# One hybrid layer: two gated FFNs around a gated linear-attention mixer

A Trainium2 kernel in Tile, and a series of changes to it. Each change is traced through the code, then its result is given.

The kernel keeps the activations `h` in SBUF and runs a gated feed-forward block, a mixer of twelve recurrent heads, a second feed-forward block and a final norm. The large weights stream in by DMA through `rawp`, are split by the Scalar and Vector engines into a high and a low part in `whp` and `wlp`, and feed three matmuls per product into three `mm` PSUM banks. Each mixer head projects `q`, `k`, `g`, its values and its gates, builds decay levels in `chain`, and leaves the rest to a generator `scan`, whose pieces `advance()` issues between the projections of later heads and inside `outpass`. `scan` uses three `sc` and two `o` banks, updates the states, and writes `oh`/`ol` pairs that four `outpass` calls multiply by the output weights. Semaphores are generated from the tile accesses, and a tile whose tag has no free slot waits at its first write until an earlier holder's last access is done.

## The inputs

The reference program's inputs, by name, type and shape:

~~~text
x_prompt: float32 [1, 256, 2048]
x_sample: float32 [8, 8, 2048]
state_hgrn: float32 [1, 8, 8, 128, 128]
state_gla: float32 [1, 8, 4, 128, 256]
meta_tokens: float32 [16, 2048]
lb_logits: float32 [2, 1024]
ffn1_norm: float32 [1, 2048]
w_ffn1_in: float32 [1, 2048, 11264]
w_ffn1_out: float32 [1, 5632, 2048]
mix_norm: float32 [1, 2048]
w_in: float32 [1, 2048, 7184]
w_alpha_up: float32 [1, 16, 512]
b_alpha: float32 [1, 512]
gnorm_a: float32 [1, 1024]
gnorm_b: float32 [1, 1024]
w_out: float32 [1, 2048, 2048]
ffn2_norm: float32 [1, 2048]
w_ffn2_in: float32 [1, 2048, 11264]
w_ffn2_out: float32 [1, 5632, 2048]
final_norm: float32 [2048]
~~~

## The kernel

This version passes the check below.

~~~python
from contextlib import ExitStack
import concourse.bass as bass
import concourse.tile as tile
from concourse import mybir
F32 = mybir.dt.float32
F32R = mybir.dt.float32r
AF = mybir.ActivationFunctionType
ALU = mybir.AluOpType
AX = mybir.AxisListType
PSUM = bass.MemoryType.PSUM
P = 128
D = 2048
KT = D // P
SEQ = 256
NB = 8
NS = 64
META = 16
NO = SEQ + NS
NT = NO + META
FF = 5632
FT = FF // P
FG = 4
FPG = FT // FG
HA = 8
HB = 4
EPS = 1e-6
QSCALE = 128 ** -0.5
GATE_TEMP = 16.0
LEVELS = (1, 2, 4, 8, 16)
UNIT = 1024
HEADS = [("a", 0), ("a", 1), ("b", 0), ("b", 1), ("b", 2), ("b", 3),
         ("a", 2), ("a", 3), ("a", 4), ("a", 5), ("a", 6), ("a", 7)]
def head_ktiles(kind, i):
    return [i] if kind == "a" else [HA + 2 * i, HA + 2 * i + 1]
WOUT_ORDER = [k for hd in HEADS for k in head_ktiles(*hd)]
PASSES = [WOUT_ORDER[4 * i:4 * i + 4] for i in range(4)]
C_ID = 0
C_MASK = 128
C_SEL = C_MASK + 192
C_NEGK = C_SEL + 32
C_NEGV = C_NEGK + 1
C_SEQ = C_NEGV + 1
C_ALL = C_SEQ + 4
V_N1, V_NM, V_N2, V_NF = 0, 16, 32, 48
V_GA = 64
V_GB = 72
V_LB = 80
V_BA = 96
V_ALL = 100
def hybrid_step(tc, xT, w1i, w1o, win, wal, wup, wou, w2i, w2o, vec, cst_in, s0a, s0b,
                y, spa, spb, ssa, ssb):
    nc = tc.nc
    ctx = ExitStack()
    with ctx:
        cst = ctx.enter_context(tc.tile_pool(name="cst", bufs=1))
        rawp = ctx.enter_context(tc.tile_pool(name="rawp", bufs=3))
        whp = ctx.enter_context(tc.tile_pool(name="whp", bufs=3))
        wlp = ctx.enter_context(tc.tile_pool(name="wlp", bufs=3))
        tmp = ctx.enter_context(tc.tile_pool(name="tmp", bufs=2))
        psm = ctx.enter_context(tc.tile_pool(name="psm", bufs=1, space=PSUM))
        h = cst.tile([P, KT, NT], F32, name="h")
        uh = cst.tile([P, KT, NT], F32R, name="uh")
        ul = cst.tile([P, KT, NT], F32R, name="ul")
        v = cst.tile([P, V_ALL], F32, name="v")
        con = cst.tile([P, C_ALL], F32, name="con")
        ones = cst.tile([P, 3, P], F32, name="ones")
        eps = cst.tile([P, 1], F32, name="eps")
        R = cst.tile([P, NT], F32, name="R")
        acc = cst.tile([P, NT], F32, name="acc")
        nc.sync.dma_start(v, vec)
        for k in range(KT):
            nc.sync.dma_start(h[:, k], xT[:, k])
        nc.gpsimd.memset(ones[:, 0], 1.0 / D)
        nc.gpsimd.memset(ones[:, 1], 1.0 / 128)
        nc.gpsimd.memset(ones[:, 2], 1.0 / 256)
        nc.gpsimd.memset(eps, EPS)
        def bank(tag, name, bufs):
            return psm.tile([P, 512], F32, tag=tag, name=name, bufs=bufs)
        def mmbank(name):
            return bank("mm", name, 3)
        def stage(src, cols, name):
            r = rawp.tile([P, UNIT], F32, tag="raw", name="r" + name)
            nc.sync.dma_start(r[:, :cols], src)
            a = whp.tile([P, UNIT], F32R, tag="wh", name="a" + name)
            nc.scalar.copy(a[:, :cols], r[:, :cols])
            b = wlp.tile([P, UNIT], F32R, tag="wl", name="b" + name)
            nc.vector.tensor_tensor(out=b[:, :cols], in0=r[:, :cols], in1=a[:, :cols].bitcast(F32),
                                    op=ALU.subtract)
            return a, b
        def mm3(ps, units, xs):
            n = len(xs)
            k = 0
            for a, b, j0, kt in units:
                for j in range(j0, j0 + kt):
                    s = slice(j * P, (j + 1) * P)
                    xh, xl = xs[k]
                    nc.tensor.matmul(ps, a[:, s], xh, start=(k == 0), stop=False)
                    nc.tensor.matmul(ps, a[:, s], xl, start=False, stop=False)
                    nc.tensor.matmul(ps, b[:, s], xh, start=False, stop=(k == n - 1))
                    k += 1
            assert k == n
        def proj(src, n, name):
            units = [(*stage(src[:, q * UNIT:(q + 1) * UNIT], UNIT, f"{name}_{q}"), 0, 8) for q in range(2)]
            ps = mmbank("p" + name)[:, :n]
            mm3(ps, units, [(uh[:, k, :n], ul[:, k, :n]) for k in range(KT)])
            return ps
        def split(dst_h, dst_l, src):
            nc.scalar.copy(dst_h, src)
            nc.vector.tensor_tensor(out=dst_l, in0=src, in1=dst_h.bitcast(F32), op=ALU.subtract)
        def sumsq(k, n):
            sq = tmp.tile([P, NT], F32, tag="t0", name="sq")
            nc.scalar.activation(sq[:, :n], h[:, k, :n], AF.Square)
            if k == 0:
                nc.vector.tensor_copy(acc[:, :n], sq[:, :n])
            else:
                nc.vector.tensor_tensor(out=acc[:, :n], in0=acc[:, :n], in1=sq[:, :n], op=ALU.add)
        def normsplit(k, n, voff):
            u = tmp.tile([P, NT], F32, tag="t1", name="u")
            nc.vector.tensor_scalar(u[:, :n], h[:, k, :n], v[:, voff + k:voff + k + 1], None, op0=ALU.mult)
            split(uh[:, k, :n], ul[:, k, :n], u[:, :n])
        def rsq(dst, src, n):
            t = tmp.tile([P, NT], F32, tag="t2", name="lnv")
            nc.scalar.activation(t[:, :n], src, AF.Ln, bias=eps)
            nc.scalar.activation(dst, t[:, :n], AF.Exp, scale=-0.5)
        def rstd(n):
            ps = mmbank("pr")[:, :n]
            nc.tensor.matmul(ps, ones[:, 0], acc[:, :n], start=True, stop=True)
            rsq(R[:, :n], ps, n)
        def ffn(tagn, wi, wo, n, after):
            with tc.tile_pool(name="hid" + tagn, bufs=2) as hidp:
                hid = {}
                def gin(g):
                    hh = hidp.tile([P, FPG, n], F32R, tag="hh", name="hh")
                    hl = hidp.tile([P, FPG, n], F32R, tag="hl", name="hl")
                    hid[g] = (hh, hl)
                    for j in range(FPG):
                        m = (g * FPG + j) * 2
                        pg = proj(wi[m], n, f"{tagn}g{m}")
                        pu = proj(wi[m + 1], n, f"{tagn}u{m}")
                        gs = tmp.tile([P, NT], F32, tag="t0", name="gs")[:, :n]
                        sg = tmp.tile([P, NT], F32, tag="t1", name="sg")[:, :n]
                        us = tmp.tile([P, NT], F32, tag="t2", name="us")[:, :n]
                        nc.vector.tensor_tensor(out=gs, in0=pg, in1=R[:, :n], op=ALU.mult)
                        nc.scalar.activation(sg, gs, AF.Sigmoid)
                        nc.vector.tensor_tensor(out=us, in0=pu, in1=R[:, :n], op=ALU.mult)
                        nc.vector.tensor_tensor(out=gs, in0=gs, in1=sg, op=ALU.mult)
                        nc.vector.tensor_tensor(out=us, in0=us, in1=gs, op=ALU.mult)
                        split(hh[:, j], hl[:, j], us)
                def gout(g):
                    hh, hl = hid[g]
                    for m in range(KT):
                        src = wo[g * KT + m]
                        units = [(*stage(src[:, :768], 768, f"{tagn}o{g}_{m}a"), 0, 6),
                                 (*stage(src[:, 768:], 640, f"{tagn}o{g}_{m}b"), 0, 5)]
                        ps = mmbank("po")[:, :n]
                        mm3(ps, units, [(hh[:, j], hl[:, j]) for j in range(FPG)])
                        nc.vector.scalar_tensor_tensor(out=h[:, m, :n], in0=ps, scalar=0.5, in1=h[:, m, :n],
                                                       op0=ALU.mult, op1=ALU.add)
                        if g == FG - 1:
                            after(m)
                for g in range(FG):
                    gin(g)
                    if g:
                        gout(g - 1)
                gout(FG - 1)
        def enter(voff, n):
            def f(k):
                normsplit(k, n, voff)
                sumsq(k, n)
            return f
        e1 = enter(V_N1, NT)
        for k in range(KT):
            e1(k)
        rstd(NT)
        nc.sync.dma_start(con, cst_in)
        ffn("f1", w1i, w1o, NT, enter(V_NM, NT))
        rstd(NT)
        with ExitStack() as mx:
            one = mx.enter_context(tc.tile_pool(name="mone", bufs=1))
            two = mx.enter_context(tc.tile_pool(name="mtwo", bufs=2))
            ident = con[:, C_ID:C_ID + P]
            lbt = one.tile([P, 5, HA], F32, name="lbt")
            l0 = v[:, V_LB:V_LB + HA]
            l1 = v[:, V_LB + HA:V_LB + 2 * HA]
            mxl, e0, e1_, lb, om = (lbt[:, i] for i in range(5))
            nc.vector.tensor_tensor(out=mxl, in0=l0, in1=l1, op=ALU.max)
            nc.vector.tensor_tensor(out=e0, in0=l0, in1=mxl, op=ALU.subtract)
            nc.vector.tensor_tensor(out=e1_, in0=l1, in1=mxl, op=ALU.subtract)
            nc.scalar.activation(e0, e0, AF.Exp)
            nc.scalar.activation(e1_, e1_, AF.Exp)
            nc.vector.tensor_tensor(out=e1_, in0=e0, in1=e1_, op=ALU.add)
            nc.vector.reciprocal(e1_, e1_)
            nc.vector.tensor_tensor(out=lb, in0=e0, in1=e1_, op=ALU.mult)
            nc.vector.tensor_scalar(om, lb, -1.0, 1.0, op0=ALU.mult, op1=ALU.add)
            at = [one.tile([P, 2, P], F32, name=f"at{i}") for i in range(2)]
            ats = [one.tile([NS, NS], F32, name=f"ats{i}") for i in range(2)]
            for t in at + ats:
                nc.gpsimd.memset(t, 0.0)
            wup_sb = one.tile([32, 512], F32, name="wup_sb")
            nc.sync.dma_start(wup_sb[0:16], wup)
            nc.sync.dma_start(wup_sb[16:32], wup)
            wal_r = rawp.tile([P, UNIT], F32, tag="raw", name="wal_r")[:, :256].rearrange("p (k c) -> p k c", k=KT)
            nc.sync.dma_start(wal_r, wal)
            wal_s = whp.tile([P, UNIT], F32R, tag="wh", name="wal_s")[:, :512].rearrange("p (k c) -> p k c", k=KT)
            nc.scalar.copy(wal_s[:, :, 0:16], wal_r)
            nc.vector.tensor_tensor(out=wal_s[:, :, 16:32], in0=wal_r, in1=wal_s[:, :, 0:16].bitcast(F32),
                                    op=ALU.subtract)
            pal = mmbank("pal")[0:32, :NT]
            for k in range(KT):
                nc.tensor.matmul(pal, wal_s[:, k], uh[:, k], start=(k == 0), stop=False)
                nc.tensor.matmul(pal, wal_s[:, k], ul[:, k], start=False, stop=(k == KT - 1))
            al = one.tile([32, NT], F32, name="al")
            nc.vector.tensor_tensor(out=al, in0=pal, in1=R[0:32], op=ALU.mult)
            def scbank(name):
                return bank("sc", name, 3)
            def chain(hd, q, k, g):
                def lev(name, n):
                    return one.tile([P, n], F32, tag=name, name=name,
                                    bufs=2 if name in ("Q128", "T8", "T128") else 1)
                q1 = lev("Q1", NO)
                nc.vector.tensor_tensor(out=q1, in0=q, in1=g[:, :NO], op=ALU.mult)
                Q = {0: q, 1: q1}
                K = {0: k, 1: k}
                T = {1: g}
                b = 1
                while b < 128:
                    nq = NO if b < 8 else SEQ
                    nk = NT if b < 16 else SEQ
                    qn = lev(f"Q{2 * b}", nq)
                    kn = lev(f"K{2 * b}", nk)
                    def halves(a, n, b=b):
                        w = a[:, :n].rearrange("p (c s t) -> p c s t", s=2, t=b)
                        return w[:, :, 0], w[:, :, 1]
                    ql, qr = halves(Q[b], nq)
                    dl, dr = halves(qn, nq)
                    Tb = T[b].rearrange("p (c s) -> p c s", s=2)
                    tl, tr = Tb[:, :, 0], Tb[:, :, 1]
                    cq, ck = nq // (2 * b), nk // (2 * b)
                    nc.vector.tensor_tensor(out=dr, in0=qr, op=ALU.mult,
                                            in1=tl[:, :cq].unsqueeze(2).broadcast_to([P, cq, b]))
                    nc.vector.tensor_copy(dl, ql)
                    kl, kr = halves(K[b], nk)
                    dl, dr = halves(kn, nk)
                    nc.vector.tensor_tensor(out=dl, in0=kl, op=ALU.mult,
                                            in1=tr[:, :ck].unsqueeze(2).broadcast_to([P, ck, b]))
                    nc.vector.tensor_copy(dr, kr)
                    nt = (NT if b < 4 else (NT if b == 4 else SEQ)) // (2 * b)
                    tn = lev(f"T{2 * b}", nt if nt % 2 == 0 else nt + 1)
                    nc.vector.tensor_tensor(out=tn[:, :nt], in0=tl[:, :nt], in1=tr[:, :nt], op=ALU.mult)
                    T[2 * b] = tn
                    Q[2 * b] = qn
                    K[2 * b] = kn
                    b *= 2
                return Q, K, T
            def scan(n, hd, Q, K, T, vs, gates, otiles):
                kind, hi = hd
                ndv = len(vs)
                dv = P * ndv
                A1 = scbank("A1")
                A2 = scbank("A2")
                lv = (0,) + LEVELS
                for i, b in enumerate(lv):
                    for c in range(2):
                        for g in range(4):
                            s = slice(128 * c + 32 * g, 128 * c + 32 * g + 32)
                            nc.tensor.matmul(A1[32 * g:32 * g + 32, 192 * c + 32 * i:192 * c + 32 * i + 32],
                                             K[b][:, s], Q[b][:, s], start=True, stop=True)
                for i, b in enumerate(lv[:4]):
                    for g in range(2):
                        s = slice(SEQ + 32 * g, SEQ + 32 * g + 32)
                        nc.tensor.matmul(A1[32 * g:32 * g + 32, 384 + 32 * i:384 + 32 * i + 32],
                                         K[b][:, s], Q[b][:, s], start=True, stop=True)
                for c in range(2):
                    for o in (0, 64):
                        ks = slice(128 * c + o, 128 * c + o + 32)
                        qs = slice(128 * c + o + 32, 128 * c + o + 64)
                        nc.tensor.matmul(A2[o:o + 32, 32 * c:32 * c + 32], K[32][:, ks], Q[32][:, qs],
                                         start=True, stop=True)
                for c in range(2):
                    nc.tensor.matmul(A2[0:64, 64 + 64 * c:128 + 64 * c], K[64][:, 128 * c:128 * c + 64],
                                     Q[64][:, 128 * c + 64:128 * c + 128], start=True, stop=True)
                A = at[n % 2]
                As = ats[n % 2]
                am = two.tile([P, 512], F32, tag="am", name="am", bufs=1)
                mk = con[:, C_MASK:C_MASK + 192]
                nc.vector.tensor_tensor(out=am[:, :384].rearrange("p (c m) -> p c m", c=2), op=ALU.mult,
                                        in0=A1[:, :384].rearrange("p (c m) -> p c m", c=2),
                                        in1=mk.unsqueeze(1).broadcast_to([P, 2, 192]))
                nc.vector.tensor_tensor(out=am[0:64, 384:], in0=A1[0:64, 384:], in1=mk[0:64, :128], op=ALU.mult)
                ac = two.tile([P, 2, 32], F32, tag="ac", name="ac", bufs=1)
                nc.vector.tensor_reduce(out=ac, in_=am[:, :384].rearrange("p (c l t) -> p c t l", c=2, l=6),
                                        axis=AX.X, op=ALU.add)
                for g in range(4):
                    r = slice(32 * g, 32 * g + 32)
                    nc.vector.tensor_copy(A[r, :, r], ac[r])
                for g in range(2):
                    r = slice(32 * g, 32 * g + 32)
                    nc.vector.tensor_reduce(out=As[r, r], in_=am[r, 384:].rearrange("p (l t) -> p t l", l=4),
                                            axis=AX.X, op=ALU.add)
                nc.scalar.copy(A[0:32, :, 32:64], A2[0:32, 0:64].rearrange("p (c t) -> p c t", c=2))
                nc.scalar.copy(A[64:96, :, 96:128], A2[64:96, 0:64].rearrange("p (c t) -> p c t", c=2))
                nc.scalar.copy(A[0:64, :, 64:128], A2[0:64, 64:192].rearrange("p (c t) -> p c t", c=2))
                yield
                ktok = two.tile([P, 3, P], F32, tag="ktok", name="ktok", bufs=1)
                vtok = two.tile([P, 3, 256], F32, tag="vtok", name="vtok", bufs=1)
                def totok(dst, srcs):
                    tp = scbank("tp")
                    for i, sr in enumerate(srcs):
                        w = sr.shape[-1]
                        nc.tensor.transpose(tp[:w, i * P:i * P + P], sr, ident)
                    nc.scalar.copy(dst[:, 0:2], tp[:, 0:256].rearrange("p (c k) -> p c k", c=2))
                    nc.scalar.copy(dst[0:80, 2], tp[0:80, 256:384])
                totok(ktok, [K[128][:, 0:128], K[128][:, 128:256], K[16][:, SEQ:NT]])
                for d in range(ndv):
                    totok(vtok[:, :, d * P:d * P + P], [vs[d][:, 0:128], vs[d][:, 128:256], vs[d][:, SEQ:NT]])
                def stacked(src, neg, tag):
                    rp = two.tile([P, 2, 4, 32], F32, tag="rp", name="rp", bufs=1)
                    nc.scalar.copy(rp, src[:, SEQ:NO].rearrange("p (w t) -> p w t", w=2).unsqueeze(2)
                                   .broadcast_to([P, 2, 4, 32]))
                    tp = scbank("tq")
                    for w in range(2):
                        nc.tensor.transpose(tp[:, w * P:w * P + P], rp[:, w].rearrange("p r t -> p (r t)"), ident)
                    hi_ = two.tile([P, 256], F32R, tag="hi_", name="hi_", bufs=1)
                    nc.scalar.copy(hi_, tp[:, :256])
                    o = two.tile([P, 256], F32R, tag=tag, name=tag, bufs=1)
                    nc.vector.scalar_tensor_tensor(out=o, in0=hi_.bitcast(F32), scalar=con[:, neg:neg + 1],
                                                   in1=tp[:, :256], op0=ALU.mult, op1=ALU.add)
                    return o
                kst = stacked(K[8], C_NEGK, "kst")
                vex = {}
                for d in range(ndv):
                    vst = stacked(vs[d], C_NEGV, "vst")
                    for w in range(2):
                        vx = two.tile([P, 4, P], F32R, tag="vx", name="vx", bufs=4)
                        for j in range(4):
                            nc.vector.tensor_scalar(vx[:, j], vst[:, w * P:w * P + P].bitcast(F32),
                                                    con[:, C_SEQ + j:C_SEQ + j + 1], None, op0=ALU.mult)
                        vex[w, d] = vx
                s0 = []
                if kind == "a":
                    st = two.tile([P, NB, P], F32, tag="s0", name="s0", bufs=3)
                    nc.sync.dma_start(st, s0a[hi])
                    s0 = [st[:, 0:4], st[:, 4:8]]
                else:
                    for w in range(2):
                        st = two.tile([P, 4, 256], F32, tag="s0", name="s0", bufs=3)
                        nc.sync.dma_start(st, s0b[hi, w])
                        s0.append(st)
                X = scbank("X")
                for w in range(2):
                    for g in range(4):
                        nc.tensor.matmul(X[32 * g:32 * g + 32, w * dv:w * dv + dv],
                                         Q[8][:, SEQ + 32 * w:SEQ + 32 * w + 32], s0[w][:, g], start=True, stop=True)
                xs = two.tile([P, 512], F32, tag="am", name="xs", bufs=1)
                nc.scalar.copy(xs[:, :2 * dv], X[:, :2 * dv])
                S = []
                for c, kk, vv in ((0, ktok[64:80, 2], vtok[64:80, 2, :dv]),
                                  (1, ktok[:, 0], vtok[:, 0, :dv]), (2, ktok[:, 1], vtok[:, 1, :dv])):
                    kv = scbank("kv")[:, :dv]
                    nc.tensor.matmul(kv, kk, vv, start=True, stop=True)
                    sn = two.tile([P, 256], F32, tag=f"S{c}", name=f"S{c}", bufs=1)[:, :dv]
                    if c == 0:
                        nc.scalar.copy(sn, kv)
                    else:
                        nc.vector.scalar_tensor_tensor(out=sn, in0=S[-1], scalar=T[128][:, c - 1:c], in1=kv,
                                                       op0=ALU.mult, op1=ALU.add)
                    S.append(sn)
                nc.sync.dma_start((spa if kind == "a" else spb)[:, hi], S[2])
                yield
                op = []
                for d in range(ndv):
                    o = bank("o", "o", 2)[:, :NO]
                    dd = slice(d * P, d * P + P)
                    for c in range(2):
                        r = slice(128 * c, 128 * c + 128)
                        nc.tensor.matmul(o[:, r], vtok[:, c, dd], A[:, c], start=True, stop=False)
                        nc.tensor.matmul(o[:, r], S[c][:, dd], Q[128][:, r], start=False, stop=True)
                    nc.tensor.matmul(o[:, SEQ:NO], vtok[0:64, 2, dd], As, start=True, stop=False)
                    for w in range(2):
                        nc.tensor.matmul(o[:, SEQ + 32 * w:SEQ + 32 * w + 32], xs[:, w * dv + d * P:w * dv + d * P + P],
                                         con[:, C_SEL:C_SEL + 32], start=False, stop=(w == 1))
                    op.append(o)
                sqs = []
                for d in range(ndv):
                    sq = tmp.tile([P, NO], F32, tag="osq", name="osq")
                    nc.scalar.activation(sq, op[d], AF.Square)
                    sqs.append(sq)
                for w in range(2):
                    for d in range(ndv):
                        pp = scbank("pp")
                        nc.tensor.matmul(pp, kst[:, w * P:w * P + P], vex[w, d].rearrange("p j v -> p (j v)"),
                                         start=True, stop=True)
                        for j in range(4):
                            sl = s0[w][:, j, d * P:d * P + P]
                            nc.vector.scalar_tensor_tensor(out=sl, in0=sl,
                                                           scalar=T[8][:, 32 + 4 * w + j:33 + 4 * w + j],
                                                           in1=pp[:, j * P:j * P + P], op0=ALU.mult, op1=ALU.add)
                if kind == "a":
                    nc.sync.dma_start(ssa[hi], st)
                else:
                    for w in range(2):
                        nc.sync.dma_start(ssb[hi, w], s0[w])
                yield
                pms = scbank("pms")[:, :NO]
                for d in range(ndv):
                    nc.tensor.matmul(pms, ones[:, ndv], sqs[d], start=(d == 0), stop=(d == ndv - 1))
                rs = tmp.tile([P, NT], F32, tag="t1", name="rs")[:, :NO]
                rsq(rs, pms, NO)
                for d in range(ndv):
                    on = tmp.tile([P, NT], F32, tag="t0", name="on")[:, :NO]
                    nc.vector.tensor_tensor(out=on, in0=op[d], in1=rs, op=ALU.mult)
                    kt = head_ktiles(kind, hi)[d]
                    nc.vector.scalar_tensor_tensor(out=on, in0=on, scalar=v[:, V_GA + kt:V_GA + kt + 1], in1=gates[d],
                                                   op0=ALU.mult, op1=ALU.mult)
                    oh, ol = otiles[d]
                    split(oh, ol, on)
                yield
            queue = []
            def advance():
                for _ in range(2 if len(queue) > 1 else 1):
                    if queue:
                        try:
                            next(queue[0])
                        except StopIteration:
                            queue.pop(0)
            mt = [0]
            def mtile(n, name):
                ps = proj(win[mt[0]], n, name)
                mt[0] += 1
                return ps
            otile = {}
            def gate(name):
                ps = mtile(NO, name)
                gs = tmp.tile([P, NT], F32, tag="t0", name="gsx")[:, :NO]
                sg = tmp.tile([P, NT], F32, tag="t1", name="sgx")[:, :NO]
                nc.vector.tensor_tensor(out=gs, in0=ps, in1=R[:, :NO], op=ALU.mult)
                nc.scalar.activation(sg, gs, AF.Sigmoid)
                return gs, sg
            def vtile(name, i):
                ps = mtile(NT, name)
                t = two.tile([P, NT], F32, tag=f"v{i}", name="vt", bufs=1)
                nc.vector.tensor_tensor(out=t, in0=ps, in1=R, op=ALU.mult)
                return t
            def gatetile(name, i):
                gs, sg = gate(name)
                t = two.tile([P, NO], F32, tag=f"g{i}", name="gt", bufs=2)
                nc.vector.tensor_tensor(out=t, in0=gs, in1=sg, op=ALU.mult)
                return t
            def head(n, hd):
                kind, hi = hd
                nm = f"{kind}{hi}"
                if kind == "a":
                    ps = mtile(NT, nm + "f")
                    advance()
                    q = one.tile([P, NO], F32, tag="Q0", name="q")
                    k = one.tile([P, NT], F32, tag="K0", name="k")
                    g = one.tile([P, NT], F32, tag="T1", name="g")
                    fs = tmp.tile([P, NT], F32, tag="t0", name="fs")
                    nc.vector.tensor_tensor(out=fs, in0=ps, in1=R, op=ALU.mult)
                    nc.scalar.activation(fs, fs, AF.Sigmoid)
                    nc.vector.tensor_scalar(g, fs, om[:, hi:hi + 1], lb[:, hi:hi + 1], op0=ALU.mult, op1=ALU.add)
                    nc.vector.tensor_scalar(k, g, -1.0, 1.0, op0=ALU.mult, op1=ALU.add)
                    gs, sg = gate(nm + "q")
                    advance()
                    nc.vector.scalar_tensor_tensor(out=q, in0=gs, scalar=QSCALE, in1=sg, op0=ALU.mult, op1=ALU.mult)
                else:
                    advance()
                    q = one.tile([P, NO], F32, tag="Q0", name="q")
                    k = one.tile([P, NT], F32, tag="K0", name="k")
                    g = one.tile([P, NT], F32, tag="T1", name="g")
                    pz = scbank("pz")[:, :NT]
                    nc.tensor.matmul(pz, wup_sb[:, hi * P:hi * P + P], al, start=True, stop=True)
                    yv = tmp.tile([P, NT], F32, tag="t0", name="yv")
                    nc.scalar.activation(yv, pz, AF.Identity, bias=v[:, V_BA + hi:V_BA + hi + 1])
                    ab = tmp.tile([P, NT], F32, tag="t1", name="ab")
                    nc.scalar.activation(ab, yv, AF.Abs)
                    nc.scalar.activation(ab, ab, AF.Exp, scale=-1.0)
                    nc.scalar.activation(ab, ab, AF.Ln, bias=1.0)
                    nc.vector.scalar_tensor_tensor(out=ab, in0=yv, scalar=0.0, in1=ab, op0=ALU.min, op1=ALU.subtract)
                    nc.scalar.activation(g, ab, AF.Exp, scale=1.0 / GATE_TEMP)
                    ps = mtile(NO, nm + "q")
                    nc.vector.scalar_tensor_tensor(out=q, in0=ps, scalar=QSCALE, in1=R[:, :NO], op0=ALU.mult,
                                                   op1=ALU.mult)
                    ps = mtile(NT, nm + "k")
                    advance()
                    nc.vector.tensor_tensor(out=k, in0=ps, in1=R, op=ALU.mult)
                QKT = chain(hd, q, k, g)
                vs = []
                for d in range(len(head_ktiles(*hd))):
                    vs.append(vtile(f"{nm}v{d}", d))
                    advance()
                gts = []
                for d in range(len(vs)):
                    gts.append(gatetile(f"{nm}g{d}", d))
                    advance()
                ots = []
                for kt in head_ktiles(*hd):
                    oh = two.tile([P, NO], F32R, tag="oh", name="oh", bufs=8)
                    ol = two.tile([P, NO], F32R, tag="ol", name="ol", bufs=8)
                    otile[kt] = (oh, ol)
                    ots.append((oh, ol))
                queue.append(scan(n, hd, *QKT, vs, gts, ots))
            def outpass(i, after=None):
                xs = [otile[kt] for kt in PASSES[i]]
                for m in range(0, KT, 2):
                    a, b = stage(wou[i, m // 2], UNIT, f"w{i}_{m}")
                    for j in range(2):
                        ps = mmbank("pw")[:, :NO]
                        mm3(ps, [(a, b, 4 * j, 4)], xs)
                        nc.vector.tensor_tensor(out=h[:, m + j, :NO], in0=h[:, m + j, :NO], in1=ps, op=ALU.add)
                        if after:
                            after(m + j)
                    if m % 4 == 2:
                        advance()
            for n, hd in enumerate(HEADS):
                head(n, hd)
                if n == 4:
                    outpass(0)
                if n == 6:
                    outpass(1)
            outpass(2)
            while queue:
                advance()
            outpass(3, enter(V_N2, NO))
        rstd(NO)
        ffn("f2", w2i, w2o, NO, lambda m: sumsq(m, NO))
        rstd(NO)
        for k in range(KT):
            yt = tmp.tile([P, NT], F32, tag="t0", name="yt")[:, :NO]
            nc.vector.scalar_tensor_tensor(out=yt, in0=h[:, k, :NO], scalar=v[:, V_NF + k:V_NF + k + 1],
                                           in1=R[:, :NO], op0=ALU.mult, op1=ALU.mult)
            nc.sync.dma_start(y[:, k], yt)
def _constants(np):
    c = np.zeros((P, C_ALL), np.float32)
    c[:, C_ID:C_ID + P] = np.eye(P, dtype=np.float32)
    s = np.arange(32)[:, None]
    t = np.arange(32)[None, :]
    ms = [(s == t)]
    for b in LEVELS:
        ms.append((s // (2 * b) == t // (2 * b)) & ((s // b) % 2 == 0) & ((t // b) % 2 == 1))
    c[:, C_MASK:C_MASK + 192] = np.tile(np.concatenate(ms, 1), (4, 1))
    r = np.arange(P)
    c[:, C_SEL:C_SEL + 32] = ((r[:, None] % 32 == t) & (t // 8 == r[:, None] // 32))
    c[:, C_NEGK] = -((r // 32) % 2)
    c[:, C_NEGV] = -(r // 64)
    for j in range(4):
        c[:, C_SEQ + j] = (r % 32) // 8 == j
    return c
def _win_tiles():
    o = {}
    at = 0
    for nm, n in (("qa", 8), ("fa", 8), ("ia", 8), ("ga", 8), ("qb", 4), ("kb", 4), ("vb", 8), ("rb", 8)):
        o[nm] = at
        at += n
    tl = []
    for kind, i in HEADS:
        if kind == "a":
            tl += [o["fa"] + i, o["qa"] + i, o["ia"] + i, o["ga"] + i]
        else:
            tl += [o["qb"] + i, o["kb"] + i, o["vb"] + 2 * i, o["vb"] + 2 * i + 1, o["rb"] + 2 * i, o["rb"] + 2 * i + 1]
    return tl
def kernel(**inputs):
    import numpy as np
    import concourse.bacc as bacc
    from concourse.bass_utils import run_bass_kernel_spmd
    g = {k: np.asarray(a) for k, a in inputs.items()}
    con = np.ascontiguousarray
    def col(a):
        return a.reshape(-1, P).T
    x = np.concatenate([g["x_prompt"].reshape(SEQ, D), g["x_sample"].reshape(NS, D), g["meta_tokens"]], 0)
    def ffn_in(w):
        return con(w.reshape(KT, P, 2, FT, P).transpose(3, 2, 1, 0, 4)).reshape(2 * FT, P, D)
    def ffn_out(w):
        return con(w.reshape(FG, FPG, P, KT, P).transpose(0, 3, 2, 1, 4)).reshape(FG * KT, P, FPG * P)
    w_in = g["w_in"].reshape(D, -1)
    main = w_in[:, :56 * P].reshape(KT, P, 56, P).transpose(2, 1, 0, 3)
    wou = g["w_out"].reshape(KT, P, KT // 2, 2, P)
    s0a = g["state_hgrn"].reshape(NB, HA, P, P).transpose(1, 2, 0, 3)
    s0b = g["state_gla"].reshape(2, 4, HB, P, 256).transpose(2, 0, 3, 1, 4)
    arrays = {
        "xT": con(x.T.reshape(KT, P, NT).transpose(1, 0, 2)),
        "w1i": ffn_in(g["w_ffn1_in"][0]),
        "w1o": ffn_out(g["w_ffn1_out"][0]),
        "win": con(main[_win_tiles()]).reshape(56, P, D),
        "wal": con(w_in[:, 56 * P:].reshape(KT, P, 16).transpose(1, 0, 2)),
        "wup": con(g["w_alpha_up"][0]),
        "wou": con(np.stack([wou[p] for p in PASSES]).transpose(0, 3, 2, 4, 1, 5)).reshape(4, 8, P, UNIT),
        "w2i": ffn_in(g["w_ffn2_in"][0]),
        "w2o": ffn_out(g["w_ffn2_out"][0]),
        "vec": con(np.concatenate([col(g["ffn1_norm"]), col(g["mix_norm"]), col(g["ffn2_norm"]), col(g["final_norm"]),
                                   col(g["gnorm_a"]), col(g["gnorm_b"]), col(g["lb_logits"]), col(g["b_alpha"])], 1)),
        "cst": _constants(np),
        "s0a": con(s0a).reshape(HA, P, NB, P),
        "s0b": con(s0b),
    }
    outs = {"y": (P, KT, NO), "spa": (P, HA, P), "spb": (P, HB, 256), "ssa": (HA, P, NB, P), "ssb": (HB, 2, P, 4, 256)}
    nc = bacc.Bacc("TRN2", target_bir_lowering=False, num_devices=1)
    args = [nc.dram_tensor("i_" + n, a.shape, mybir.dt.from_np(a.dtype), kind="ExternalInput").ap()
            for n, a in arrays.items()]
    args += [nc.dram_tensor("o_" + n, s, F32, kind="ExternalOutput").ap() for n, s in outs.items()]
    with tile.TileContext(nc) as tc:
        hybrid_step(tc, *args)
    res = run_bass_kernel_spmd(nc, [{"i_" + n: a for n, a in arrays.items()}], core_ids=[0]).results[0]
    yT = res["o_y"].transpose(2, 1, 0).reshape(NO, D)
    return (con(yT[:SEQ]).reshape(1, SEQ, D), con(yT[SEQ:]).reshape(NB, 8, D),
            con(res["o_spa"].transpose(1, 0, 2)).reshape(1, 1, HA, P, P),
            con(res["o_spb"].transpose(1, 0, 2)).reshape(1, 1, HB, P, 256),
            con(res["o_ssa"].transpose(2, 0, 1, 3)).reshape(1, NB, HA, P, P),
            con(res["o_ssb"].transpose(1, 3, 0, 2, 4)).reshape(1, NB, HB, P, 256))
~~~

## The check

Each version is built for the chip and then run in the instruction-level simulator with its race detector on. The run must end, and the outputs must be finite and agree with the reference within bounds. A version can fail by a data race (a PSUM bank conflict among them), a semaphore race, a deadlock, NaN or inf, wrong values, a read of memory that it has not written, or a refusal by the build. The simulator fills memory that was never written with NaN and refuses most reads of bytes that still belong to an earlier tile. Tile gives a tile its slot at its first write; tiles of one tag take their slots in the order in which the code first writes them, while other ready work may be reordered; a deadlock over slots is found when the kernel is built.

## Change 1, to the kernel above

~~~diff
--- before.py
+++ after.py
@@ -53,7 +53,7 @@
     ctx = ExitStack()
     with ctx:
         cst = ctx.enter_context(tc.tile_pool(name="cst", bufs=1))
-        rawp = ctx.enter_context(tc.tile_pool(name="rawp", bufs=3))
+        rawp = ctx.enter_context(tc.tile_pool(name="rawp", bufs=4))
         whp = ctx.enter_context(tc.tile_pool(name="whp", bufs=3))
         wlp = ctx.enter_context(tc.tile_pool(name="wlp", bufs=3))
         tmp = ctx.enter_context(tc.tile_pool(name="tmp", bufs=2))
@@ -215,8 +215,7 @@
                 return bank("sc", name, 3)
             def chain(hd, q, k, g):
                 def lev(name, n):
-                    return one.tile([P, n], F32, tag=name, name=name,
-                                    bufs=2 if name in ("Q128", "T8", "T128") else 1)
+                    return one.tile([P, n], F32, tag=name, name=name)
                 q1 = lev("Q1", NO)
                 nc.vector.tensor_tensor(out=q1, in0=q, in1=g[:, :NO], op=ALU.mult)
                 Q = {0: q, 1: q1}
@@ -443,31 +442,26 @@
                 return t
             def gatetile(name, i):
                 gs, sg = gate(name)
-                t = two.tile([P, NO], F32, tag=f"g{i}", name="gt", bufs=2)
+                t = two.tile([P, NO], F32, tag=f"g{i}", name="gt", bufs=1)
                 nc.vector.tensor_tensor(out=t, in0=gs, in1=sg, op=ALU.mult)
                 return t
             def head(n, hd):
                 kind, hi = hd
                 nm = f"{kind}{hi}"
+                q = one.tile([P, NO], F32, tag="Q0", name="q")
+                k = one.tile([P, NT], F32, tag="K0", name="k")
+                g = one.tile([P, NT], F32, tag="T1", name="g")
                 if kind == "a":
                     ps = mtile(NT, nm + "f")
-                    advance()
-                    q = one.tile([P, NO], F32, tag="Q0", name="q")
-                    k = one.tile([P, NT], F32, tag="K0", name="k")
-                    g = one.tile([P, NT], F32, tag="T1", name="g")
                     fs = tmp.tile([P, NT], F32, tag="t0", name="fs")
                     nc.vector.tensor_tensor(out=fs, in0=ps, in1=R, op=ALU.mult)
                     nc.scalar.activation(fs, fs, AF.Sigmoid)
                     nc.vector.tensor_scalar(g, fs, om[:, hi:hi + 1], lb[:, hi:hi + 1], op0=ALU.mult, op1=ALU.add)
                     nc.vector.tensor_scalar(k, g, -1.0, 1.0, op0=ALU.mult, op1=ALU.add)
+                    advance()
                     gs, sg = gate(nm + "q")
-                    advance()
                     nc.vector.scalar_tensor_tensor(out=q, in0=gs, scalar=QSCALE, in1=sg, op0=ALU.mult, op1=ALU.mult)
                 else:
-                    advance()
-                    q = one.tile([P, NO], F32, tag="Q0", name="q")
-                    k = one.tile([P, NT], F32, tag="K0", name="k")
-                    g = one.tile([P, NT], F32, tag="T1", name="g")
                     pz = scbank("pz")[:, :NT]
                     nc.tensor.matmul(pz, wup_sb[:, hi * P:hi * P + P], al, start=True, stop=True)
                     yv = tmp.tile([P, NT], F32, tag="t0", name="yv")
@@ -481,10 +475,11 @@
                     ps = mtile(NO, nm + "q")
                     nc.vector.scalar_tensor_tensor(out=q, in0=ps, scalar=QSCALE, in1=R[:, :NO], op0=ALU.mult,
                                                    op1=ALU.mult)
+                    advance()
                     ps = mtile(NT, nm + "k")
-                    advance()
                     nc.vector.tensor_tensor(out=k, in0=ps, in1=R, op=ALU.mult)
                 QKT = chain(hd, q, k, g)
+                advance()
                 vs = []
                 for d in range(len(head_ktiles(*hd))):
                     vs.append(vtile(f"{nm}v{d}", d))
~~~

This change gives `rawp` four slots, leaves the `chain` level tiles and `g0`/`g1` one slot each, and moves the `advance()` calls in `head`. Two things are to be checked: whether single-slot tiles from `K0` to `Q128` can be released by `scan` pieces that the code places after their successors' first writes, and whether `gt` can wait for the old gate's last read while `t0` and `t1` keep slots for `scan`.

In an "a" head the pieces now stand after `k`, after `chain`, after `vtile` and after `gatetile`. Piece one reads old `K0`, `Q0` and the levels for the `A1` and `A2` matmuls. Piece two reads `K8`, `K16`, `K128`, `Q8`, `T128`, and piece three reads `Q128` and `T8`. Each piece takes its own head's tiles and `sc` or `o` banks whose earlier holders are released by instructions earlier in the code. None reads a new level, so each is ready while new `k`, `Q8` or `Q128` waits, and each slot is released.

In a "b" head piece four precedes `gatetile`. In an "a" head one `gatetile` precedes it, so one `gs` and one `sg` wait, holding one of two slots in `t0` and `t1`. `rs` and `on` take the others; `b3`'s two `on` tiles can use that slot in turn. `in1=gates[d]` is read and `gt` follows.

`rawp` adds 4,096 bytes; the levels give back 1,200 and the gates 2,560. The pools total 211,484 of about 212,800 bytes, so they fit.

Verdict: it passes the check.

Result: the version passed the check.

## Change 2, to the kernel above

~~~diff
--- before.py
+++ after.py
@@ -443,18 +443,17 @@
                 return t
             def gatetile(name, i):
                 gs, sg = gate(name)
-                t = two.tile([P, NO], F32, tag=f"g{i}", name="gt", bufs=2)
+                t = two.tile([P, NO], F32, tag=f"g{i}", name="gt", bufs=1)
                 nc.vector.tensor_tensor(out=t, in0=gs, in1=sg, op=ALU.mult)
                 return t
             def head(n, hd):
                 kind, hi = hd
                 nm = f"{kind}{hi}"
+                q = one.tile([P, NO], F32, tag="Q0", name="q")
+                k = one.tile([P, NT], F32, tag="K0", name="k")
+                g = one.tile([P, NT], F32, tag="T1", name="g")
                 if kind == "a":
                     ps = mtile(NT, nm + "f")
-                    advance()
-                    q = one.tile([P, NO], F32, tag="Q0", name="q")
-                    k = one.tile([P, NT], F32, tag="K0", name="k")
-                    g = one.tile([P, NT], F32, tag="T1", name="g")
                     fs = tmp.tile([P, NT], F32, tag="t0", name="fs")
                     nc.vector.tensor_tensor(out=fs, in0=ps, in1=R, op=ALU.mult)
                     nc.scalar.activation(fs, fs, AF.Sigmoid)
~~~

This change gives `g0`/`g1` one slot each, calls `tile()` for `q`, `k` and `g` at the top of `head`, and removes the "a" branch's first `advance()`. Two things are to be checked: whether the old `K0` tile can be released by the `scan` piece now advanced after the new `k` is written, and whether old gates can be released while waiting `gs` and `sg` occupy `t0` and `t1` slots.

In head 1 `nc.vector.tensor_scalar(k, g, -1.0, 1.0, op0=ALU.mult, op1=ALU.add)` precedes the advance that runs head 0's first piece. Old `K0` is read by head 0's `chain` and that piece's matmuls, which take old levels and `sc` banks, never the new `k`. They run while `k` waits, and `K0` is released. The early `tile()` calls take no slot.

An "a" head now makes three advances for four pieces, so head 7's last piece falls after `gate(nm + "q")` of head 9. Head 8's `gt` waits for it, its `gs` and `sg` holding one of two slots in `t0` and `t1`; head 9's query pair holds the others. That pair goes when `q` is written, which needs `Q0` from head 8's first piece. That piece takes slots of `sc`, `am` and `ac`, none of `t0` or `t1`, and head 7's `pms`, before it in `sc`, is read into `lnv` in `t2`, so it runs. `rs` and `on` then get slots, the old gate is read, and `gt` is written. In heads 10 and 11 the previous head's first piece also waits for `xs`, freed by a third piece that takes slots of `o`, `sc` and `osq` only.

Verdict: it passes the check.

Result: the version passed the check.

## Change 3, to the kernel above

~~~diff
--- before.py
+++ after.py
@@ -215,8 +215,7 @@
                 return bank("sc", name, 3)
             def chain(hd, q, k, g):
                 def lev(name, n):
-                    return one.tile([P, n], F32, tag=name, name=name,
-                                    bufs=2 if name in ("Q128", "T8", "T128") else 1)
+                    return one.tile([P, n], F32, tag=name, name=name)
                 q1 = lev("Q1", NO)
                 nc.vector.tensor_tensor(out=q1, in0=q, in1=g[:, :NO], op=ALU.mult)
                 Q = {0: q, 1: q1}
~~~

This change drops the `bufs` argument in `lev`, so `Q128`, `T8` and `T128` have one slot each, like the other level tiles. Two things are to be checked: whether the old `Q128` can be released by the `o` matmuls that the code places after the next `chain`, and whether the old `T8` can be released by the state update into `s0` without needing the new head's levels.

The second piece of the old `scan` stands before `chain`, the third after the first `vtile`. New `Q128` is first written at `b` = 64 and waits for the old one, read by the matmul with `S[c][:, dd], Q[128][:, r]` in the third piece. The other per-head operands of the `o` matmuls, `vtok`, `A`, `As`, `S` and `xs`, come from pieces one and two. The two `o` banks are freed by the fourth piece of the scan before it, also earlier in the code. No operand comes from the new head, so these matmuls run while the new `Q128` waits.

New `T8` is written at `b` = 4, and `Q16` onward wait behind it. Old `T8` is last read as `scalar=T[8][:, 32 + 4 * w + j:33 + 4 * w + j]` in the third piece. That update needs `s0`, loaded in piece two, and `pp`, a matmul of the old head's `kst` and `vex` into one of three `sc` banks. It runs, `T8` is released, and the new `chain` goes on.

`T128` is read in piece two, before the new `chain`, so one slot serves it.

Verdict: it passes the check.

Result: the version passed the check.

## Change 4, to the kernel above

~~~diff
--- before.py
+++ after.py
@@ -346,12 +346,13 @@
                         st = two.tile([P, 4, 256], F32, tag="s0", name="s0", bufs=3)
                         nc.sync.dma_start(st, s0b[hi, w])
                         s0.append(st)
+                yield
                 X = scbank("X")
                 for w in range(2):
                     for g in range(4):
                         nc.tensor.matmul(X[32 * g:32 * g + 32, w * dv:w * dv + dv],
                                          Q[8][:, SEQ + 32 * w:SEQ + 32 * w + 32], s0[w][:, g], start=True, stop=True)
-                xs = two.tile([P, 512], F32, tag="am", name="xs", bufs=1)
+                xs = two.tile([P, 512], F32, tag="xs", name="xs", bufs=1)
                 nc.scalar.copy(xs[:, :2 * dv], X[:, :2 * dv])
                 S = []
                 for c, kk, vv in ((0, ktok[64:80, 2], vtok[64:80, 2, :dv]),
~~~

This change adds a `yield` before `X` in `scan` and moves `xs` from the `am` tag to its own `xs` tag. Two things are to be checked: whether SBUF has room for the separate `xs` slot beside all other pools open in the mixer, and whether the old single-slot `Q8` can be released by the `X` matmuls now advanced after the next head's `chain`.

When pool `mtwo` is placed, `cst`, the three weight pools, `tmp` and `one` are open; the `hid` pool has closed. The Trainium skill's page "SBUF — State Buffer" gives 224 KiB per partition less 16 KiB of descriptor scratch, about 212,800 bytes. `cst` takes 70,572, of which `h`, `uh` and `ul` are 3 × 21,504. `rawp`, `whp` and `wlp` take 9 × 4,096 = 36,864. `tmp` takes 6 × 1,344 + 2 × 1,280 = 10,624. `one` takes 30,240 with two slots for `Q128`, `T8` and `T128`. That leaves about 64,500.

In `mtwo`, `oh` and `ol` take 20,480, `s0` 12,288, `vx` 8,192, the gates 5,120, and the remaining tags with `am` 16,768: 62,848 in all. The separate `xs` slot of 512 floats adds 2,048 and makes 64,896, which is about 400 bytes more than is left, before any padding.

The `X` matmuls read their own head's `Q[8]` and `s0`, and no new level, so `Q8` could be released. The pool itself finds no room.

Verdict: the build refuses it.

Result: the version was refused by the build.

~~~text
ValueError: Not enough space for pool "mtwo" with 63.375 kb per partition, max_allocated=0 in MemoryType.SB. There was 62.84375 kb per partition left
  Pool allocated at kernel.py:180
  line 603, in kernel: hybrid_step(tc, *args)
  line 54, in hybrid_step: with ctx:
~~~
